# A change to a kernel

A Trainium2 kernel in raw Bass for eight cores. Each change is traced through the code before it is run; then its result is given, and at the end why.

## The inputs

From the reference program:

~~~python
D_MODEL = 1024
BATCH = 1
SEQ = 512
DEPTH = 1
DEC_BATCH = 8
DEC_SEQ = 1
PAST_LEN = 512
PAGE_SIZE = 128
HEAD_DIM = 64
HEADS_PER_GROUP = 4
DIL_GROUPS = ((128, 1), (512, 4), (2048, 16))
N_ATT_GROUPS = len(DIL_GROUPS)
ATT_WIDTH = N_ATT_GROUPS * HEADS_PER_GROUP * HEAD_DIM
ATT_OUT = HEADS_PER_GROUP * HEAD_DIM
QBLOCK = 128
POOL_WINDOWS = (2, 4, 8, 16)
N_POOL_GROUPS = len(POOL_WINDOWS)
POOL_WIDTH = D_MODEL // 2
POOL_GROUP = POOL_WIDTH // N_POOL_GROUPS
POOL_BUF = max(POOL_WINDOWS) - 1
SSM_WIDTH = D_MODEL // 2
SSM_GROUP_CH = 16
SSM_GROUPS = SSM_WIDTH // SSM_GROUP_CH
SSM_STATE = 64
N_BRANCH = 3
IN_COLS = 3 * ATT_WIDTH + POOL_WIDTH + SSM_WIDTH + N_BRANCH * D_MODEL
SPLIT_POINTS = (ATT_WIDTH, 2 * ATT_WIDTH, 3 * ATT_WIDTH,
                3 * ATT_WIDTH + POOL_WIDTH, 3 * ATT_WIDTH + POOL_WIDTH + SSM_WIDTH)
D_FF = ((8 * D_MODEL + 3 * 256 - 1) // (3 * 256)) * 256
ALPHA = (2 * DEPTH) ** 0.25
BETA = (8 * DEPTH) ** -0.25
LN_EPS = 1e-5
~~~

The reference program's inputs, by name, type and shape, before any split over the cores:

~~~text
x_prompt: float32 [1, 512, 1024]
x_sample: float32 [8, 1, 1024]
cache_k_w128: float32 [1, 8, 128, 4, 64]
cache_v_w128: float32 [1, 8, 128, 4, 64]
cache_k_w512: float32 [1, 8, 512, 4, 64]
cache_v_w512: float32 [1, 8, 512, 4, 64]
cache_k_w2048: float32 [1, 8, 512, 4, 64]
cache_v_w2048: float32 [1, 8, 512, 4, 64]
state_pool: float32 [1, 8, 15, 512]
state_ssm_re: float32 [1, 8, 32, 64]
state_ssm_im: float32 [1, 8, 32, 64]
w_in: float32 [1, 1024, 6400]
pool_w: float32 [1, 4, 128, 128]
pool_scale: float32 [1, 512]
ssm_lambda_re: float32 [1, 32, 64]
ssm_lambda_im: float32 [1, 32, 64]
ssm_b_re: float32 [1, 32, 64, 16]
ssm_b_im: float32 [1, 32, 64, 16]
ssm_c_re: float32 [1, 32, 16, 64]
ssm_c_im: float32 [1, 32, 16, 64]
ssm_d: float32 [1, 512]
ssm_log_step: float32 [1, 32]
ssm_w_glu: float32 [1, 512, 512]
w_br_att: float32 [1, 256, 1024]
w_br_pool: float32 [1, 512, 1024]
w_br_ssm: float32 [1, 512, 1024]
w_out: float32 [1, 1024, 1024]
ln1_g: float32 [1, 1024]
ln1_b: float32 [1, 1024]
ffn_w_gate: float32 [1, 1024, 2816]
ffn_w_up: float32 [1, 1024, 2816]
ffn_w_down: float32 [1, 2816, 1024]
ln2_g: float32 [1, 1024]
ln2_b: float32 [1, 1024]
~~~

## The kernel

This version passes the check below. Parts that the changes do not touch are left out, as marked.

~~~python
import math
from contextlib import ExitStack
import numpy as np
import concourse.bass as bass
from concourse import mybir
F32 = mybir.dt.float32
I32 = mybir.dt.int32
ALU = mybir.AluOpType
ACT = mybir.ActivationFunctionType
AX = mybir.AxisListType
P = 128
CORES = 8
D = 1024
SEQ, DEC = 512, 8
KD = D // P
FF = 2816
KF = FF // P
N_GROUPS, HEADS, E = 3, 4, 64
WINDOWS = (128, 512, 2048)
DILATION = (1, 4, 16)
PAST = 512
POOL_W = (2, 4, 8, 16)
PBUF = 15
MIX = 512
ATT = N_GROUPS * HEADS * E
COL_K, COL_V, COL_POOL, COL_SSM, COL_GATE = ATT, 2 * ATT, 3 * ATT, 3 * ATT + MIX, 3 * ATT + 2 * MIX
CH = 8
OWN = SEQ // CH
T = OWN + 1
COLS = SEQ + 1
PARTNER0, OWN0 = SEQ - 2 * OWN, SEQ - OWN
W1 = 2 * OWN + 1
SPLIT = 256
ALPHA = 2.0 ** 0.25
EPS = 1e-5
BIG = 1e30
ROUND = 1.5 * 2.0 ** 23
SLOPE = [[2.0 ** (-8.0 * (HEADS * g + h + 1) / 12) for h in range(HEADS)] for g in range(N_GROUPS)]
KEYS = SEQ + 2 * OWN + OWN
HALF_COLS, QUART = D // 2, D // 4
WIDE = HALF_COLS + QUART
PAIRS = 16
DKEYS = (P, P, PAST // DILATION[2])
DK = sum(DKEYS)
DCOLS = DK + N_GROUPS
TILES = 4
QUAD = P // TILES
KORDER = (0, 4, 1, 5, 2, 6, 3, 7)
FFW = 512
N_FF = -(-FF // FFW)
def group_table():
# ... lines 52 to 55 left out
    out += [("K1", KD, [(win, COL_K + 256 + P * h) for h in range(2)]),
# ... lines 57 to 59 left out
            ("POOL", KD, [(win, COL_POOL + P * g) for g in range(4)])]
    for b, name in ((0, "GA"), (1, "GP"), (2, "GS")):
        out += [(name, KD, [(win, COL_GATE + D * b + P * o) for o in range(8)])]
    for name, w, k in (("BP", "w_br_pool", 4), ("GLU", "ssm_w_glu", 4), ("BA", "w_br_att", 2), ("BS", "w_br_ssm", 4), ("OUT", "w_out", KD)):
# ... lines 64 to 69 left out
GROUPS = group_table()
INDEX = {name: n for n, (name, _, _) in enumerate(GROUPS)}
BLOCKS_OF = {name: k * len(panels) for name, k, panels in GROUPS}
FIRST = {}
for _name, _, _ in GROUPS:
    FIRST[_name] = sum(BLOCKS_OF[n] for n in FIRST)
N_BLOCKS = sum(BLOCKS_OF.values())
CHUNK = 16
N_CHUNKS = N_BLOCKS // CHUNK
assert N_BLOCKS % CHUNK == 0
IN_HALVES = ("Q", "KV2", "GLU")
ROWS = {name: (k, len(panels)) for name, k, panels in GROUPS
        if name in ("GA", "GP", "GS", "BP", "BS", "BA", "OUT", "DN") or name[:2] == "FF"}
TAKEN = {"GA": 6, "GP": 6, "GS": 6}
TAKEN.update({f"FF{i}": 6 for i in range(N_FF)})
TAKEN["DN"] = 18
def k_order(name):
    return KORDER if name == "OUT" or name[:2] == "FF" else tuple(range(ROWS[name][0]))
PANELS, PANEL_OF_CHUNK, TILED_CHUNK, LAST_TILED = {}, {}, {}, {}
TAKEN_CHUNK, LAST_TAKEN = {}, {}
_whole = _halves = 0
for _name, _k, _panels in GROUPS:
    if _name in ROWS:
        assert FIRST[_name] % CHUNK == 0 and BLOCKS_OF[_name] % CHUNK == 0
        for _c in range(FIRST[_name] // CHUNK, (FIRST[_name] + BLOCKS_OF[_name]) // CHUNK):
            TILED_CHUNK[_c] = 1 + max([0, *TILED_CHUNK.values(), *LAST_TILED.values()])
            if _c < (FIRST[_name] + TAKEN.get(_name, 0) * len(_panels)) / CHUNK:
                LAST_TAKEN[_name] = TAKEN_CHUNK[_c] = len(TAKEN_CHUNK) + 1
        if _name == "DN":
            TILED_CHUNK[_c] += 1
        LAST_TILED[_name] = TILED_CHUNK[_c] + (_name in TAKEN and _name != "DN")
    else:
        for _j in range(len(_panels)):
            _whole, _halves = _whole + (_name not in IN_HALVES), _halves + (_name in IN_HALVES)
            for _b in range(_k):
                PANEL_OF_CHUNK[(FIRST[_name] + _j * _k + _b) // CHUNK] = (_whole, _halves)
        PANELS[_name] = (0, _halves) if _name in IN_HALVES else (_whole, 0)
VEC = {}
for _name, _n in (("ln1_g", 8), ("ln1_b", 8), ("ln2_g", 8), ("ln2_b", 8), ("pool_scale", 4), ("ssm_d", 4), ("lam_re", 16),
                  ("lam_im", 16), ("log_step", 16), ("h0_re", 16), ("h0_im", 16), ("rfix", 8)):
    _at = sum(s.stop - s.start for s in VEC.values())
    VEC[_name] = slice(_at, _at + _n)
N_VEC = sum(s.stop - s.start for s in VEC.values())
X_PIECES = 2
X_BLOCKS = KD // X_PIECES
IDLE = {"start": 6, "m": 4, "x1": 4}
AFTER = {"K00": [("bt", 0)], "K01": [("v", 0), ("bt", 1)], "V00": [("v", 1), ("bt", 2)], "K1": [("v", 2)], "Q": [("bt", 3)],
         "KV2": [("v", 3), ("vtok",)], "POOL": [("scores", 0)]}
INSIDE = {("GA", 3): [("scores", 1)], ("GA", 7): [("turn", 0)], ("GP", 3): [("turn", 1), ("dscores",)], ("GP", 7): [("y",)],
          ("GS", 1): [("dturn",)], ("GS", 2): [("pm",)], ("GS", 4): [("pv",)]}
TAKEN_SIDE = {name: n % 2 for n, name in enumerate(TAKEN)}
RING0 = FREE0 = 7
AREAS = {"u": (9, 1), "x": (14, 2), "early": (21, 4)}
LATE_CONSTANTS = 45
def chunk_slots():
    free, slots, n = list(range(RING0)), [], RING0
    starts = {first: count for first, count in AREAS.values()}
    for i in range(N_CHUNKS):
        if i in starts:
            free = list(range(n, n + starts[i])) + free
            n += starts[i]
        slots.append(free.pop(0))
        free.append(slots[-1])
    return slots
def build(nc, io):
    ctx = ExitStack()
    with ctx:
        place = [((nc.sbuf_base + 31) // 32) * 32]
        def region(size):
            where = place[0]
            place[0] += (size + 31) // 32 * 32
            return where
        def at(name, shape, dt=F32, offset=None):
            where = region(4 * int(np.prod(shape[1:]))) if offset is None else offset
            return nc.alloc_sbuf_tensor_at(name, shape, dt, offset=where)
        class Area:
            def __init__(self, size):
                self.start, self.next, self.end = region(size), 0, size
            def at(self, name, shape, dt=F32):
                t = at(name, shape, dt, self.start + self.next)
                self.next += (4 * int(np.prod(shape[1:])) + 31) // 32 * 32
                assert self.next <= self.end, (name, self.next)
                return t
        class Over:
            def __init__(self, start, end):
                self.next, self.end = start, end
            def at(self, name, shape):
                t = at(name, shape, F32, self.next)
                self.next += (4 * int(np.prod(shape[1:])) + 31) // 32 * 32
                assert self.next <= self.end, (name, self.next)
                return t
        ring_slots = [at(f"ring{n}", [P, CHUNK * P]) for n in range(RING0)]
        vec = at("vec", [P, N_VEC])
        ones = at("ones", [P, P])
        small = at("small", [P, 32])
        tg = at("tg", [P, 3, WIDE])
        stat = at("stat", [P, 2, 6])
        rstat = at("rstat", [P, 2, TILES, 6])
        mv = at("mv", [P, 2, 2])
        std_t = at("std_t", [P, 2])
        rstd = at("rstd", [P, 2])
        eye2 = at("eye2", [P, P])
        same = at("same", [P, 2, P])
        mask = at("mask", [P, 2, TILES])
        k_out = tg[:, 2, 0:6 * T].rearrange("p (o t) -> p o t", o=6)
        upool = at("upool", [P, 4, T])
        diff = at("diff", [P, 4, T])
        yp = at("yp", [P, 4, T])
        gel = at("gel", [P, 4, T])
        gtmp = at("gtmp", [P, 4, T])
        both_y = region(4 * 6 * T + 32)
        ys = at("ys", [P, 4, T], F32, both_y)
        ya = at("ya", [P, 2, T], F32, both_y + 4 * 4 * T + 16)
        v_out = at("v_out", [P, 6, T], F32, both_y)
        hfin = at("hfin", [P, 2, PAIRS, 2])
        dsc = at("dsc", [HEADS, DCOLS])
        dbias = at("dbias", [HEADS, DCOLS])
        ring_places = []
        def ring_area(name, where):
            ring_places.extend(where + 4 * CHUNK * P * n for n in range(AREAS[name][1]))
            return where
        u_ssm = at("u_ssm", [P, 4, CH, T], F32, ring_area("u", region(4 * 4 * CH * T)))
        x_t = at("x", [P, KD, COLS], F32, ring_area("x", region(4 * KD * COLS)))
        x = x_t[:, :, :]
        x_own = at("x_own", [P, KD, 5, T])
        u_own = at("u_own", [P, 4, T])
        early = Area(49 * 1024)
        ring_area("early", early.start)
        tail = Over(early.start + 4 * CHUNK * P * AREAS["early"][1], early.start + early.end)
        acc = tail.at("acc", [P, 2, 2 * HALF_COLS])
        g2, b2 = tail.at("g2", [P, WIDE]), tail.at("b2", [P, WIDE])
        ring_slots += [nc.alloc_sbuf_tensor_at(f"ring{RING0 + n}", [P, CHUNK * P], F32, offset=where) for n, where in enumerate(ring_places)]
        par = early.at("par", [P, 34, PAIRS])
        bb = early.at("bb", [P, 2, PAIRS, 16])
        t1 = early.at("t1", [P, 1024])
        t2 = early.at("t2", [P, 1024])
        rot = early.at("rot", [P, 6, 2, PAIRS])
        e = early.at("e", [P, 2, PAIRS, OWN])
        bps = [early.at(f"bp{n}", [P, 2, 4, 16, CH]) for n in range(2)]
        bt = early.at("bt", [P, 2, 4, P])
        ust = [early.at(f"ust{n}", [P, 8, T]) for n in range(4)]
        vsb = early.at("vsb", [P, 4, 2 * T])
        wrot = early.at("wrot", [P, 2, 4, OWN])
        grot = early.at("grot", [P, 2, 4, OWN])
        decay = early.at("decay", [P, 4, OWN])
        hd = early.at("hd", [P, 2, PAIRS])
        cw = at("cw", [P, 2, PAIRS, 32])
        hst = at("hst", [P, 4, 2, 4, T])
        xbar = x_own[:, :, 1:5, :].rearrange("p k g t -> p g k t")
        poolw = at("poolw", [P, 4, P])
        spool = at("spool", [PBUF, MIX])
        sel = at("sel", [PBUF, 4, T])
        ident = at("ident", [P, P])
        q_t = at("q_t", [P, 6, T])
        att = Area(41 * 1024)
        k0, v0 = att.at("k0", [P, 2, COLS]), att.at("v0", [P, 2, COLS])
        k1, v1 = att.at("k1", [P, 2, W1]), att.at("v1", [P, 2, W1])
        k2, v2 = att.at("k2", [P, 2, T]), att.at("v2", [P, 2, T])
        v_tok = att.at("v_tok", [P, 6, 2 * P])
        bias = att.at("bias", [P, 2, KEYS])
        sc = att.at("sc", [P, 2, KEYS])
        pt = att.at("pt", [P, 2, 6 * P])
        kc = att.at("kc", [P, 2, DCOLS])
        cv = att.at("cv", [P, 3, 2 * P])
        qbd = att.at("qbd", [P, N_GROUPS, 2, HEADS])
        vd = att.at("vd", [P, 2, N_GROUPS])
        ptd = att.at("ptd", [P, 3, HEADS])
        late = Over(att.start, att.start + att.end)
        z, wide, m = (late.at(n, [P, WIDE]) for n in ("z", "wide", "m"))
        m_t = late.at("m_t", [P, KD, T])
        xh = late.at("xh", [P, WIDE])
        x1_t = late.at("x1_t", [P, KD, T])
        f_t = late.at("f_t", [P, KF, T])
        yout = late.at("yout", [P, WIDE])
        again = Over(att.start, att.start + 3 * 4 * WIDE)
        ft, fa, fo = (again.at(n, [P, 2, 3 * P]) for n in ("ft", "fa", "fo"))
        assert place[0] <= nc.sbuf_usable_end, place[0]
        ps = ctx.enter_context(nc.psum_tensor("ps", [P, 8, 512], F32))
        sems = {}
        def sem(name):
            if name not in sems:
                sems[name] = ctx.enter_context(nc.semaphore(name))
            return sems[name]
# ... lines 253 to 255 left out
        def wait_tiles(engine, n):
            for q in range(TILES):
                engine.wait_ge(tile_done[q], n)
        def wait_panels(engine, count):
            whole, halves = count
            if whole:
                engine.wait_ge(panel_done, whole)
            if halves:
                for g in range(2):
                    engine.wait_ge(half_done[g], halves)
        def wait_group(engine, name):
            if name in ROWS:
                wait_tiles(engine, LAST_TILED[name])
            else:
                wait_panels(engine, PANELS[name])
        def slot_of(name):
            return INDEX[name] % 2
        def wait_drained(engine, name):
            engine.wait_ge(drained[slot_of(name)], INDEX[name] // 2 + 1)
        def bank(name, n=0):
            return ps[:, 2 * slot_of(name) + n, :]
        def narrow(name, panels, width=T, first=0):
            return bank(name)[:, first:first + panels * width].rearrange("p (o t) -> p o t", o=panels)
        def both_banks(name, width=WIDE):
            return ps[:, 2 * slot_of(name):2 * slot_of(name) + 2, :].rearrange("p b c -> p (b c)")[:, 0:width]
        slots = chunk_slots()
        users = {}
        for i, n in enumerate(slots):
            users.setdefault(n, []).append(i)
        own = x_own[:, :, 0, :]
        def ff_part(name, up):
            if name == f"FF{N_FF - 1}":
                both = ps[:, 2 * slot_of(name):2 * slot_of(name) + 2, 0:2 * P]
                return both[:, :, P * up:P * up + P]
            return both_banks(name).rearrange("p (a s c) -> p a s c", a=3, s=2)[:, :, up, :]
        block = ctx.enter_context(nc.Block())
        @block.sync
        def _(sp):
            def weights(i):
                turn = users[slots[i]].index(i)
                if turn:
                    before = users[slots[i]][turn - 1]
                    if before in TILED_CHUNK:
                        wait_tiles(sp, TILED_CHUNK[before])
                        if before in TAKEN_CHUNK:
                            sp.wait_ge(sem("taken_done"), TAKEN_CHUNK[before])
                    else:
                        wait_panels(sp, PANEL_OF_CHUNK[before])
                elif i == AREAS["u"][0]:
                    for ct in range(4):
                        sp.wait_ge(sem(f"stacked{ct}"), 16 * 8)
                elif i == AREAS["x"][0]:
                    wait_group(sp, "V1")
                    sp.wait_ge(sem("xbar_done"), 1)
                    sp.wait_ge(sem("own_done"), 1)
                elif i == AREAS["early"][0]:
                    sp.wait_ge(sem("h_done"), 4)
                if i == LATE_CONSTANTS:
                    for t, src in ((g2, "g2"), (b2, "b2")):
                        sp.dma_start(t[:, :], io[src]).then_inc(sem("gb_in"), 16)
                sp.dma_start(ring_slots[slots[i]][:, :], io["stream"][i]).then_inc(sem(f"chunk_in{slots[i]}"), 16)
            def stack(ct):
                wait_drained(sp, f"U{ct}")
                sp.wait_ge(sem("stack_zeros"), 1)
                for g in range(8):
                    sp.dma_start(ust[ct][:, g, :], u_ssm[16 * g:16 * g + 16, ct, :, :]).then_inc(sem(f"stacked{ct}"), 16)
            sp.dma_start(vec[:, :], io["vec"]).then_inc(sem("vec_in"), 16)
            weights(0)
            for n in range(X_PIECES):
                sp.dma_start(x[:, X_BLOCKS * n:X_BLOCKS * n + X_BLOCKS, :], io["x"][n]).then_inc(sem(f"x_in{n}"), 16)
            for i in range(1, FREE0):
                weights(i)
            stack(0)
            stack(1)
            weights(FREE0)
            stack(2)
            stack(3)
            for i in range(FREE0 + 1, N_CHUNKS):
                weights(i)
            for n in range(3):
# ... lines 336 to 343 left out
        def _(pool):
            count = [0]
            tt = nc.gpsimd.tensor_tensor
            def link(ins):
                count[0] += 1
                ins.then_inc(sem("pool_seq"), 1)
                pool.wait_ge(sem("pool_seq"), count[0])
            nc.gpsimd.memset(ones[:, :], 1.0)
            nc.gpsimd.memset(small[:, 0:1], EPS)
# ... lines 353 to 377 left out
        def _(pe):
            mm = nc.tensor.matmul
            def tr(out, in_):
                n = in_.partition_size()
                return nc.tensor.transpose(out, in_, ident[0:n, 0:n])
            def moves(name, j, k):
                if name[0] == "U" or name[:2] in ("K0", "V0"):
                    return [(x[:, k, 0:SPLIT], bank(name)[:, 0:SPLIT]), (x[:, k, SPLIT:COLS], bank(name, 1)[:, 0:COLS - SPLIT])]
                if name in ("K1", "V1"):
                    return [(x[:, k, PARTNER0:COLS], bank(name)[:, W1 * j:W1 * j + W1])]
                if name == "POOL":
                    out = bank(name, j // 2)[:, 2 * T * (j % 2):2 * T * (j % 2) + 2 * T]
                    return [(x_own[:, k, 0:j + 2:j + 1, :], out.rearrange("p (n t) -> p n t", n=2))]
                col = gel[:, k, :] if name == "GLU" else own[:, k, :]
                return [(col, bank(name)[:, T * j:T * j + T])]
            def start_group(name):
                n = INDEX[name]
                if n >= 2:
                    pe.wait_ge(drained[n % 2], n // 2)
            def gemm(name, blocks, panels):
                start_group(name)
                for j in range(panels):
                    for k in range(blocks):
                        b = FIRST[name] + j * blocks + k
                        i = b // CHUNK
                        if b % CHUNK == 0:
                            pe.wait_ge(sem(f"chunk_in{slots[i]}"), 16 * (users[slots[i]].index(i) + 1))
                        if name == "U0" and k % X_BLOCKS == 0:
                            pe.wait_ge(sem(f"x_in{k // X_BLOCKS}"), 16)
# ... lines 407 to 422 left out
            def tiled(name):
# ... lines 424 to 435 left out
                for i, k in enumerate(order):
                    b = FIRST[name] + i * panels
                    c = b // CHUNK
                    if b % CHUNK == 0:
                        pe.wait_ge(sem(f"chunk_in{slots[c]}"), 16 * (users[slots[c]].index(c) + 1))
                    if name == "OUT" and i % 4 == 0:
                        pe.wait_ge(sem("mt_act"), 1)
# ... lines 443 to 473 left out
            def residual(name, src):
                for k in range(KD):
                    for g in range(2):
                        q = 2 * (k // 4) + g
                        mm(bank(name)[QUAD * q:QUAD * q + QUAD, P * (k % 4):P * (k % 4) + P], src[:, k, QUAD * g:QUAD * g + QUAD], eye2[:, :],
                           start=k % 4 == 0, stop=False, skip_group_check=True)
                for k in range(KD):
                    q = k // 2
                    mm(bank(name, 1)[QUAD * q:QUAD * q + QUAD, P * (k % 2):P * (k % 2) + P], src[:, k, T - QUAD:T], eye2[:, :],
                       start=k % 2 == 0, stop=False, skip_group_check=True)
            def turn_m():
                pe.wait_ge(sem("m_done"), 1)
                for b in range(2):
                    ins = tr(ps[:, 5, P * b:P * b + P], m[:, HALF_COLS + P * b:HALF_COLS + P * b + P])
                ins.then_inc(sem("m_turned"), 1)
                for n, c in enumerate((4, 6)):
                    pe.wait_ge(sem("m_done"), n + 2)
                    for b in range(2):
                        ins = tr(ps[:, c, P * b:P * b + P], m[:, 2 * P * n + P * b:2 * P * n + P * b + P])
                    ins.then_inc(sem("m_turned"), 1)
            def turn_x():
                pe.wait_ge(sem("xh_done"), 1)
                for b in range(2):
                    ins = tr(ps[:, 5, P * b:P * b + P], xh[:, HALF_COLS + P * b:HALF_COLS + P * b + P])
                ins.then_inc(sem("x_turned"), 1)
                pe.wait_ge(sem("xh_done"), 2)
                for b, c in ((0, 4), (1, 6)):
                    tr(ps[:, c, 0:P], xh[:, P * b:P * b + P]).then_inc(sem("x_turned"), 1)
                wait_drained(pe, "OUT")
                tr(ps[:, 7, 0:P], xh[:, 2 * P:3 * P]).then_inc(sem("x_turned"), 1)
                pe.wait_ge(sem("x1_dve"), 1)
                tr(ps[:, 5, 0:P], xh[:, 3 * P:4 * P]).then_inc(sem("x_turned"), 1)
            def turn_f(i):
                wait_drained(pe, f"FF{i}")
                if i >= 2:
                    pe.wait_ge(sem("ft_done"), i - 1)
                c = 6 + i % 2
                for b in range(3 if i < N_FF - 1 else 2):
                    ins = tr(ps[:, c, P * b:P * b + P], fo[:, i % 2, P * b:P * b + P])
                ins.then_inc(sem("f_turned"), 1)
            def stats(n):
                pe.wait_ge(sem("same_in"), 32)
                pe.wait_ge(sem("stat_done"), n + 1)
                for kind, groups in ((0, 2), (1, TILES)):
                    ins = mm(ps[:, 5, 256 + 32 * kind:256 + 32 * kind + 6 * groups], same[:, kind, :],
                             rstat[:, kind, 0:groups, :].rearrange("p j s -> p (j s)"), start=True, stop=True)
                ins.then_inc(sem("stat_spread"), 1)
            def turn_b(ct):
                pe.wait_ge(sem("powers_done"), ct + 1)
                pe.wait_ge(sem("ident_in"), 16)
                if ct:
                    pe.wait_ge(sem("bt_copied"), ct)
                for n in range(2):
                    for q in range(4):
                        ins = tr(ps[:, 6 + n, P * q:P * q + P], bps[ct % 2][:, n, q, :, :].rearrange("p c s -> p (c s)"))
                ins.then_inc(sem("bt_turned"), 1)
# ... lines 530 to 554 left out
            def scores(hc):
                if hc == 0:
                    pe.wait_ge(sem("vtok_copied"), 1)
                    wait_drained(pe, "KV2")
                    wait_drained(pe, "Q")
                else:
                    pe.wait_ge(sem("scored"), hc)
                for h in range(2):
                    r = slice(64 * h, 64 * h + 64)
                    mm(ps[r, 7, 0:SEQ], q_t[r, hc, 0:OWN], k0[r, hc, 0:SEQ], start=True, stop=True)
                    mm(ps[r, 6, 0:2 * OWN], q_t[r, 2 + hc, 0:OWN], k1[r, hc, 0:2 * OWN], start=True, stop=True)
                    ins = mm(ps[r, 6, 2 * OWN:3 * OWN], q_t[r, 4 + hc, 0:OWN], k2[r, hc, 0:OWN], start=True, stop=True)
                ins.then_inc(sem("s_formed"), 1)
            def turn(hc):
                pe.wait_ge(sem("p_normed"), hc + 1)
                if hc == 0:
                    pe.wait_ge(sem("vtok_copied"), 1)
                else:
                    pe.wait_ge(sem("pt_copied"), hc)
                for kt in range(6):
                    n = OWN if kt == 5 else P
                    ins = tr(ps[0:n, 4 + kt // 4, P * (kt % 4):P * (kt % 4) + P], sc[:, hc, P * kt:P * kt + n])
                ins.then_inc(sem("p_turned"), 1)
            def decode_scores():
                pe.wait_ge(sem("scored"), 2)
                pe.wait_ge(sem("dec_ready"), 1)
                pe.wait_ge(sem("kc_in"), 16)
                c0 = 0
                for g in range(N_GROUPS):
                    for c, n in ((c0, DKEYS[g]), (DK + g, 1)):
                        for hc in range(2):
                            ins = mm(ps[0:HEADS, 6, c:c + n], qbd[:, g, hc, :], kc[:, hc, c:c + n], start=hc == 0, stop=hc == 1)
                    c0 += DKEYS[g]
                ins.then_inc(sem("ds_formed"), 1)
            def decode_turn():
                pe.wait_ge(sem("dp_normed"), 1)
                for kt in range(3):
                    n = P if kt < 2 else DCOLS - 2 * P
                    tr(ps[0:n, 7, HEADS * kt:HEADS * kt + HEADS], dsc[:, P * kt:P * kt + n])
                for hc in range(2):
                    ins = mm(ps[32:32 + N_GROUPS, 7, P + P * hc:2 * P + P * hc], vd[:, hc, :], ident[:, :], start=True, stop=True)
                ins.then_inc(sem("dp_turned"), 1)
            def ssm_out():
                pe.wait_ge(sem("dmax_done"), 1)
                pe.wait_ge(sem("h_done"), 4)
                for ct in range(4):
                    for n in range(2):
                        for q in range(4):
                            ins = mm(ps[32 * q:32 * q + 32, 6, T * ct:T * ct + T], cw[:, n, 4 * ct + q, :], hst[:, ct, n, q, :],
                                     start=n == 0, stop=n == 1)
                            if ct == 3 and n == 1:
                                ins.then_inc(sem("y_formed"), 1)
# ... lines 607 to 625 left out
            def pool_map():
                pe.wait_ge(sem("pt_copied"), 2)
                wait_drained(pe, "POOL")
                pe.wait_ge(sem("poolw_in"), 16)
                for g in range(4):
                    ins = mm(ps[:, 5, T * g:T * g + T], poolw[:, g, :], diff[:, g, :], start=True, stop=True)
                ins.then_inc(sem("pm_formed"), 1)
            def keep_warm(n):
                pe.wait_ge(sem("ones_set"), 1)
                for _ in range(n):
                    mm(ps[:, 6, 0:4 * T], ones[:, :], x_own[:, 0, 0:4, :].rearrange("p g t -> p (g t)"), start=True, stop=True)
            def warm_up():
                pe.wait_ge(sem("ones_set"), 1)
                for _ in range(IDLE["start"]):
                    mm(ps[:, 6, 0:P], ones[:, :], ones[:, :], start=True, stop=True)
# ... lines 641 to 645 left out
            for name, blocks, panels in GROUPS:
# ... lines 647 to 659 left out
                else:
                    gemm(name, blocks, len(panels))
                for s in AFTER.get(name, []):
                    todo[s[0]](*s[1:])
            stats(1)
        @block.scalar
        def _(act):
            A = nc.scalar.activation
            def load(dst, src, name):
                act.dma_start(dst, src).then_inc(sem(name), 16)
# ... lines 670 to 692 left out
            def drain(name):
# ... lines 694 to 700 left out
                    A(u_ssm[:, n, CH - 1, OWN:T], bank(name, 1)[:, COLS - SPLIT - 1:COLS - SPLIT], ACT.Copy)
                    A(u_own[:, n, :], bank(name, 1)[:, OWN0 - SPLIT:COLS - SPLIT], ACT.Copy).then_inc(done, 1)
                elif name[:2] in ("K0", "V0"):
                    dst, n = {"K": k0, "V": v0}[name[0]], int(name[-1])
                    A(dst[:, n, 0:SPLIT], bank(name)[:, 0:SPLIT], ACT.Copy)
                    A(dst[:, n, SPLIT:COLS], bank(name, 1)[:, 0:COLS - SPLIT], ACT.Copy).then_inc(done, 1)
                elif name in ("K1", "V1"):
                    A((k1 if name == "K1" else v1)[:, :, :], narrow(name, 2, W1), ACT.Copy).then_inc(done, 1)
                elif name == "KV2":
                    A(k2[:, :, :], narrow(name, 2), ACT.Copy)
                    A(v2[:, :, :], narrow(name, 2, T, 2 * T), ACT.Copy).then_inc(done, 1)
                elif name == "Q":
                    A(q_t[:, :, :], narrow(name, 6), ACT.Copy).then_inc(done, 1)
                elif name == "POOL":
                    both = ps[:, 2 * slot_of(name):2 * slot_of(name) + 2, 0:4 * T].rearrange("p b (g w) -> p b g w", g=2)
                    A(upool[:, :, :].rearrange("p (b g) t -> p b g t", g=2), both[:, :, :, 0:T], ACT.Copy)
                    A(diff[:, :, :].rearrange("p (b g) t -> p b g t", g=2), both[:, :, :, T:2 * T], ACT.Copy).then_inc(done, 1)
                elif name[0] == "G" and name != "GLU":
                    A(tg[:, "APS".index(name[1]), :], both_banks(name), ACT.Tanh, scale=0.5).then_inc(done, 1)
                elif name == "GLU":
                    A(gtmp[:, :, :], narrow(name, 4), ACT.Tanh, scale=0.25).then_inc(done, 1)
            def bt_copy(ct):
                act.wait_ge(sem("bt_turned"), ct + 1)
                if ct:
                    for g in range(2):
                        act.wait_ge(sem(f"v_formed{g}"), ct)
                A(bt[:, :, :, :].rearrange("p n q s -> p n (q s)"), ps[:, 6:8, :], ACT.Copy).then_inc(sem("bt_copied"), 1)
            def v_copy(ct):
                for g in range(2):
                    act.wait_ge(sem(f"v_formed{g}"), ct + 1)
                if ct:
                    act.wait_ge(sem("v_used"), ct)
                A(vsb[:, :, :].rearrange("p (b q) c -> p b (q c)", b=2), ps[:, 4:6, 0:4 * T], ACT.Copy).then_inc(sem("v_copied"), 1)
            def vtok_copy():
                act.wait_ge(sem("vtok_turned"), 1)
                A(v_tok[:, 0:4, :].rearrange("p (b k) c -> p b (k c)", b=2), ps[:, 4:6, :], ACT.Copy)
                A(v_tok[:, 4, :], ps[:, 6, 0:2 * P], ACT.Copy)
                A(v_tok[0:OWN, 5, :], ps[0:OWN, 6, 2 * P:4 * P], ACT.Copy).then_inc(sem("vtok_copied"), 1)
            def exp(hc):
                act.wait_ge(sem("max_done"), hc + 1)
                A(sc[:, hc, :], sc[:, hc, :], ACT.Exp, bias=small[:, 4 + hc:5 + hc], scale=E ** -0.5,
                  accum_out=small[:, 8 + hc:9 + hc]).then_inc(sem("exp_done"), 1)
            def turned(hc):
                act.wait_ge(sem("p_turned"), hc + 1)
                A(pt[:, hc, 0:4 * P], ps[:, 4, :], ACT.Copy)
                A(pt[:, hc, 4 * P:5 * P], ps[:, 5, 0:P], ACT.Copy)
                A(pt[0:OWN, hc, 5 * P:6 * P], ps[0:OWN, 5, P:2 * P], ACT.Copy).then_inc(sem("pt_copied"), 1)
            def decode_exp():
                act.wait_ge(sem("dmax_done"), 1)
                A(dsc[:, :], dsc[:, :], ACT.Exp, bias=small[0:HEADS, 12:13], scale=E ** -0.5,
                  accum_out=small[0:HEADS, 13:14]).then_inc(sem("dexp_done"), 1)
            def decode_turned():
                act.wait_ge(sem("dp_turned"), 1)
                n = DCOLS - 2 * P
                A(ptd[:, 0:2, :], ps[:, 7, 0:2 * HEADS].rearrange("p (k h) -> p k h", k=2), ACT.Copy)
                A(ptd[0:n, 2, :], ps[0:n, 7, 2 * HEADS:3 * HEADS], ACT.Copy)
                A(cv[32:32 + N_GROUPS, 2, :], ps[32:32 + N_GROUPS, 7, P:3 * P], ACT.Copy).then_inc(sem("dp_copied"), 1)
            def ya_copy():
                act.wait_ge(sem("pv_formed"), 2)
                act.wait_ge(sem("kv_sent"), 32)
                A(ya[:, :, :], ps[:, 4, 0:2 * T].rearrange("p (o t) -> p o t", o=2), ACT.Copy).then_inc(sem("ya_done"), 1)
            def gelu():
                act.wait_ge(sem("gel_in"), 1)
                A(gtmp[:, :, :], gtmp[:, :, :], ACT.Tanh, scale=math.sqrt(2 / math.pi)).then_inc(sem("gel_tanh"), 1)
            def std(n):
                A(small[:, 16:17], small[:, 0:1], ACT.Sqrt)
                act.wait_ge(sem("var_done"), n + 1)
                A(std_t[:, :], mv[:, :, 1], ACT.Sqrt, bias=small[:, 0:1]).then_inc(sem("std_done"), 1)
            def m_copy():
                act.wait_ge(sem("m_turned"), 2)
                A(m_t[:, :, 0:OWN].rearrange("p (h b) t -> p b h t", h=2)[:, 0:2],
                  ps[:, 4, 0:2 * P].rearrange("p (b h t) -> p b h t", b=2, h=2), ACT.Copy).then_inc(sem("mt_act"), 1)
            def x1_copy():
                for b, c in ((0, 4), (2, 7)):
                    act.wait_ge(sem("x_turned"), b + 2)
                    for h in range(2):
                        k = 4 * h + b
                        g, s = (vec[:, VEC[f"ln1_{v}"]][:, k:k + 1] for v in "gb")
                        ins = A(x1_t[:, k, 0:OWN], ps[:, c, OWN * h:OWN * h + OWN], ACT.Identity, bias=s, scale=g)
                    ins.then_inc(sem("x1_act"), 1)
            def f_tanh(i):
                name = f"FF{i}"
                wait_group(act, name)
                if i >= 2:
                    wait_drained(act, f"FF{i - 2}")
                src = ff_part(name, 0)
                dst = ft[:, i % 2, 0:src.shape[1] * P].rearrange("p (a c) -> p a c", c=P)
                A(dst, src, ACT.Tanh, scale=0.5).then_inc(sem("f_tanh"), 1)
# ... lines 789 to 800 left out
            def send_kv():
                for n, name in enumerate(("out_k", "out_v")):
                    act.wait_ge(sem("kv_packed"), n + 1)
                    act.dma_start(io[name], (k_out, v_out)[n][:, :, :]).then_inc(sem("kv_sent"), 16)
            def send_rest():
                wait_drained(act, "POOL")
                act.dma_start(io["out_pool"], upool[:, :, :]).then_inc(sem("pool_sent"), 16)
                act.wait_ge(sem("h_done"), 4)
                act.dma_start(io["out_h"], hfin[:, :, :, :]).then_inc(sem("h_sent"), 16)
            for step in ("U0", (loads, 0), "U1", (loads, 1), "U2", (loads, 2), "U3", (loads, 3), "K00", (bt_copy, 0), "K01", (v_copy, 0),
                         (bt_copy, 1), "V00", (v_copy, 1), (bt_copy, 2), "V01", "K1", (v_copy, 2), "V1", "Q", (bt_copy, 3), "KV2", (v_copy, 3),
                         (vtok_copy,), "POOL", (exp, 0), (exp, 1), "GA", (send_kv,), (turned, 0), (turned, 1), (decode_exp,),
                         "GP", (gelu,), (send_rest,), (decode_turned,), (ya_copy,), "GS", "GLU"):
                if isinstance(step, str):
# ... lines 815 to 825 left out
            std(1)
            act.wait_ge(sem("kv_sent"), 32)
            act.wait_ge(sem("pool_sent"), 16)
            act.wait_ge(sem("h_sent"), 16)
        @block.vector
        def _(dve):
            V = nc.vector
            count = [0]
            told = {}
            def link(ins):
                count[0] += 1
                ins.then_inc(sem("dve_seq"), 1)
                dve.wait_ge(sem("dve_seq"), count[0])
            def tell(ins, name):
                told[name] = told.get(name, 0) + 1
                ins.then_inc(sem(name), 1)
                dve.wait_ge(sem(name), told[name])
            def cmul(out_r, out_i, a, s_r, s_i, conj, u, w, part):
                tt = V.tensor_tensor
                tt(u, a, s_r, ALU.mult)
                link(tt(w, a, s_i, ALU.mult))
                tt(out_r, part(u, 0), part(w, 1), ALU.add if conj else ALU.subtract)
                link(tt(out_i, part(u, 1), part(w, 0), ALU.subtract if conj else ALU.add))
            LR, LI, ST, MAG, RED, RHALF, SIN, SHALF = range(8)
            (TMP, TMP2, TMP3, COS, CFR, CFI, LBR, LBI, L2R, L2I, L4R, L4I, L8R, L8I, PR, PI, A8, TH, KI, NUM, NUM2,
             W1_, W2_, W3_, W4_) = range(8, 33)
            def v(n):
                return par[:, n, :]
            def cmul_par(out, a, b, conj):
                s_r, s_i = (v(b + n).unsqueeze(1).broadcast_to([P, 2, PAIRS]) for n in range(2))
                cmul(v(out), v(out + 1), par[:, a:a + 2, :], s_r, s_i, conj, par[:, W1_:W1_ + 2, :], par[:, W3_:W3_ + 2, :],
                     lambda x, n: x[:, n, :])
            def tt(out, a, b, op):
                link(V.tensor_tensor(v(out), v(a), v(b), op))
            def unit_square():
                both = par[:, PR:PR + 2, :]
                V.tensor_tensor(par[:, TMP:TMP + 2, :], both, both, ALU.mult)
                tt(TMP3, PR, PI, ALU.mult)
                V.tensor_tensor(v(PR), v(TMP), v(TMP2), ALU.subtract)
                link(V.tensor_scalar(v(PI), v(TMP3), 2.0, None, ALU.mult))
                link(V.tensor_tensor(par[:, TMP:TMP + 2, :], both, both, ALU.mult))
                tt(TMP, TMP, TMP2, ALU.add)
                link(V.tensor_scalar(v(TMP), v(TMP), -0.5, 1.5, ALU.mult, ALU.add))
                link(V.tensor_tensor(both, both, v(TMP).unsqueeze(1).broadcast_to([P, 2, PAIRS]), ALU.mult))
            def params():
                def ts(out, a, s1, s2, o1, o2):
                    link(V.tensor_scalar(v(out), v(a), s1, s2, o1, o2))
                def stt(out, a, s, b, o1, o2):
                    link(V.scalar_tensor_tensor(v(out), v(a), s, v(b), o1, o2))
                def exp(out, a):
                    ts(a, a, -87.0, 88.0, ALU.max, ALU.min)
                    ts(TMP, a, math.log2(math.e), ROUND, ALU.mult, ALU.add)
                    ts(TMP, TMP, -ROUND, None, ALU.add, ALU.bypass)
                    stt(TMP2, TMP, -0.693359375, a, ALU.mult, ALU.add)
                    stt(TMP2, TMP, 2.12194440e-4, TMP2, ALU.mult, ALU.add)
                    ts(TMP3, TMP2, 1 / 5040.0, None, ALU.mult, ALU.bypass)
                    for d in (720.0, 120.0, 24.0, 6.0, 2.0, 1.0):
                        stt(TMP3, TMP3, 1 / d, TMP2, ALU.add, ALU.mult)
                    link(V.tensor_scalar(v(KI).bitcast(I32), v(TMP), 127.0, 2.0 ** 23, ALU.add, ALU.mult))
                    stt(out, TMP3, 1.0, KI, ALU.add, ALU.mult)
# ... lines 886 to 942 left out
            def rotations():
                for k in range(6):
                    link(V.tensor_copy(rot[:, k, :, :], par[:, PR:PR + 2, :]))
                    if k < 5:
                        unit_square()
# ... lines 948 to 960 left out
            def scan(ct):
                aq = slice(4 * ct, 4 * ct + 4)
                link(V.tensor_copy(decay[:, :, :], par[:, A8, aq].unsqueeze(2).broadcast_to([P, 4, OWN])))
                link(V.memset(decay[:, :, 0:1], 0.0))
                dve.wait_ge(sem("v_copied"), ct + 1)
                w1, w2 = (x[:, 0:8 * OWN].rearrange("p (n q c) -> p n q c", n=2, q=4) for x in (t1, t2))
                e_r, e_i = (e[:, n, aq, :].unsqueeze(1).broadcast_to([P, 2, 4, OWN]) for n in range(2))
                both = vsb[:, :, :].rearrange("p q (n c) -> p n q c", n=2)
                h = hst[:, ct]
                V.tensor_tensor(h[:, :, :, OWN:T], hd[:, :, aq].unsqueeze(3), both[:, :, :, OWN:T], ALU.add)
                cmul(wrot[:, 0], wrot[:, 1], both[:, :, :, 0:OWN], e_r, e_i, True, w1, w2, lambda x, n: x[:, n])
                for n in range(2):
                    ins = V.tensor_tensor_scan(grot[:, n].rearrange("p q c -> p (q c)"), decay[:, :, :].rearrange("p q c -> p (q c)"),
                                               wrot[:, n].rearrange("p q c -> p (q c)"), 0.0, ALU.mult, ALU.add)
                tell(ins, "v_used")
                cmul(h[:, 0, :, 0:OWN], h[:, 1, :, 0:OWN], grot[:, :, :, :], e_r, e_i, False, w1, w2, lambda x, n: x[:, n])
                tell(V.tensor_copy(hfin[:, :, aq, :], h[:, :, :, OWN - 1:T]), "h_done")
            def scores(hc):
                dve.wait_ge(sem("s_formed"), hc + 1)
                V.tensor_tensor(sc[:, hc, 0:SEQ], ps[:, 7, :], bias[:, hc, 0:SEQ], ALU.add)
                tell(V.tensor_tensor(sc[:, hc, SEQ:KEYS], ps[:, 6, 0:KEYS - SEQ], bias[:, hc, SEQ:KEYS], ALU.add), "scored")
                link(V.reduce_max(small[:, 2 + hc:3 + hc], sc[:, hc, :], AX.X))
                tell(V.tensor_scalar(small[:, 4 + hc:5 + hc], small[:, 2 + hc:3 + hc], -E ** -0.5, None, ALU.mult), "max_done")
            def normalise(hc):
                dve.wait_ge(sem("exp_done"), hc + 1)
                link(V.reciprocal(small[:, 6 + hc:7 + hc], small[:, 8 + hc:9 + hc]))
                tell(V.tensor_scalar(sc[:, hc, :], sc[:, hc, :], small[:, 6 + hc:7 + hc], None, ALU.mult), "p_normed")
            def decode():
                r = slice(0, HEADS)
                dve.wait_ge(sem("ds_formed"), 1)
                link(V.tensor_tensor(dsc[:, :], ps[r, 6, 0:DCOLS], dbias[:, :], ALU.add))
                link(V.reduce_max(small[r, 11:12], dsc[:, :], AX.X))
                tell(V.tensor_scalar(small[r, 12:13], small[r, 11:12], -E ** -0.5, None, ALU.mult), "dmax_done")
                dve.wait_ge(sem("dexp_done"), 1)
                link(V.reciprocal(small[r, 14:15], small[r, 13:14]))
                tell(V.tensor_scalar(dsc[:, :], dsc[:, :], small[r, 14:15], None, ALU.mult), "dp_normed")
            def gelu():
                dve.wait_ge(sem("y_formed"), TILES)
                for ct in range(4):
                    c = VEC["ssm_d"].start + ct
                    ins = V.scalar_tensor_tensor(gel[:, ct, :], u_own[:, ct, :], vec[:, c:c + 1], ps[:, 6, T * ct:T * ct + T],
                                                 ALU.mult, ALU.add)
                link(ins)
                link(V.tensor_tensor(gtmp[:, :, :], gel[:, :, :], gel[:, :, :], ALU.mult))
                link(V.tensor_scalar(gtmp[:, :, :], gtmp[:, :, :], 0.044715, 1.0, ALU.mult, ALU.add))
                tell(V.tensor_tensor(gtmp[:, :, :], gtmp[:, :, :], gel[:, :, :], ALU.mult), "gel_in")
                dve.wait_ge(sem("gel_tanh"), 1)
                tell(V.scalar_tensor_tensor(gel[:, :, :], gtmp[:, :, :], 1.0, gel[:, :, :], ALU.add, ALU.mult), "gel_done")
            def pool_scale():
                dve.wait_ge(sem("pm_formed"), 1)
                s = vec[:, VEC["pool_scale"]].unsqueeze(2).broadcast_to([P, 4, T])
                V.tensor_tensor(yp[:, :, :], ps[:, 5, 0:4 * T].rearrange("p (o t) -> p o t", o=4), s, ALU.mult).then_inc(sem("yp_done"), 1)
            def glu():
                wait_drained(dve, "GLU")
                tell(V.scalar_tensor_tensor(ys[:, :, :], gtmp[:, :, :], 1.0, gel[:, :, :], ALU.add, ALU.mult), "ys_done")
            def branch(name):
                wait_group(dve, name)
                n = "APS".index(name[1])
                wait_drained(dve, ("GA", "GP", "GS")[n])
                done = drained[slot_of(name)]
                if name == "BP":
                    dve.wait_ge(sem("pv_formed"), 2)
                    dve.wait_ge(sem("kv_sent"), 32)
                    V.scalar_tensor_tensor(z[:, :], tg[:, n, :], 1.0, both_banks(name), ALU.add, ALU.mult).then_inc(done, 1)
                    wait_drained(dve, name)
                if name == "BA":
                    V.scalar_tensor_tensor(wide[:, :], tg[:, n, :], 1.0, both_banks(name), ALU.add, ALU.mult).then_inc(done, 1)
                    wait_drained(dve, name)
                    link(V.tensor_tensor(z[:, :], wide[:, :], z[:, :], ALU.add))
                if name == "BS":
                    for i, part in enumerate(PARTS):
                        ins = V.scalar_tensor_tensor(wide[:, part], tg[:, n, part], 1.0, both_banks(name)[:, part], ALU.add, ALU.mult)
                        if i < 2:
                            link(ins)
# ... lines 1035 to 1038 left out
            PARTS = (slice(HALF_COLS, WIDE), slice(0, QUART), slice(QUART, HALF_COLS))
            def decode_column(ready, src, dst):
                dve.wait_ge(sem(ready), 1)
                view = src.rearrange("p (b q r) -> p q b r", b=2, q=TILES)[:, :, :, QUAD - 1]
                return view, dst[:, :, T - 1].rearrange("p (q b) -> p q b", q=TILES)
            def m_copy():
                view, dst = decode_column("m_turned", ps[:, 5, 0:2 * P], m_t)
                V.tensor_copy(dst, view).then_inc(sem("mt_dve"), 1)
                dve.wait_ge(sem("m_turned"), 3)
                V.tensor_copy(m_t[:, :, 0:OWN].rearrange("p (h b) t -> p b h t", h=2)[:, 2:4],
                              ps[:, 6, 0:2 * P].rearrange("p (b h t) -> p b h t", b=2, h=2)).then_inc(sem("mt_dve"), 1)
            def moments(n, name):
                dve.wait_ge(sem("same_in"), 32)
                wait_group(dve, name)
                V.bn_stats(stat[:, 0, :], bank(name)[:, 0:HALF_COLS])
                link(V.bn_stats(stat[:, 1, :], bank(name, 1)[:, 0:QUART]))
                tell(V.tensor_tensor(rstat[:, :, :, :], stat[:, :, :].unsqueeze(2).broadcast_to([P, 2, TILES, 6]),
                                     mask[:, :, :].unsqueeze(3).broadcast_to([P, 2, TILES, 6]), ALU.mult), "stat_done")
                dve.wait_ge(sem("stat_spread"), n + 1)
                V.bn_aggr(mv[:, 0, :], ps[:, 5, 256:256 + 12])
                tell(V.bn_aggr(mv[:, 1, :], ps[:, 5, 288:288 + 24]), "var_done")
            def inverse(n):
                dve.wait_ge(sem("std_done"), n + 1)
                link(V.reciprocal(rstd[:, :], std_t[:, :]))
# ... lines 1063 to 1084 left out
            def swiglu(i):
                name = f"FF{i}"
                dve.wait_ge(sem("f_tanh"), i + 1)
                wait_group(dve, name)
                gate, up = ff_part(name, 0), ff_part(name, 1)
                a = gate.shape[1]
                t_, s_, o_ = (t[:, i % 2, 0:a * P].rearrange("p (a c) -> p a c", c=P) for t in (ft, fa, fo))
                link(V.scalar_tensor_tensor(s_, t_, 1.0, gate, ALU.add, ALU.mult))
                if i >= 2:
                    dve.wait_ge(sem("f_turned"), i - 1)
                V.tensor_tensor(o_, s_, up, ALU.mult).then_inc(drained[slot_of(name)], 1)
            def take(name, first, last):
                blocks, panels = ROWS[name]
                n, side, src = P * panels, TAKEN_SIDE[name], {"D": f_t, "F": x1_t, "G": own}[name[0]]
                if name == "GA":
                    dve.wait_ge(sem("own_done"), 1)
                for i, k in list(enumerate(k_order(name)))[first:last]:
                    b = FIRST[name] + i * panels
                    c = b // CHUNK
                    if b % CHUNK == 0 or i == first:
                        dve.wait_ge(sem(f"chunk_in{slots[c]}"), 16 * (users[slots[c]].index(c) + 1))
                    if name == "DN" and k % 4 == 0:
                        dve.wait_ge(sem("ft_done"), k // 4 + 1)
                    w = ring_slots[slots[c]][:, P * (b % CHUNK):P * (b % CHUNK) + n]
                    out, token = acc[:, side, 0:n], src[:, k, T - 1:T]
                    if i == 0:
                        older = list(TAKEN).index(name) - 2
                        if older >= 0:
                            wait_group(dve, list(TAKEN)[older])
                        ins = V.tensor_scalar(out, w, token, None, ALU.mult)
                    else:
                        ins = V.scalar_tensor_tensor(out, w, token, out, ALU.mult, ALU.add)
                    if (b + panels) % CHUNK == 0 or i == TAKEN[name] - 1:
                        tell(ins, "taken_done")
                    else:
# ... lines 1120 to 1134 left out
                def step(s):
                    c = P * (s % 4) + OWN * (s // 4)
                    return x[:, :, c:c + OWN]
                def total(g, w=slice(0, OWN)):
                    return xbar[:, g, :, w]
# ... lines 1140 to 1212 left out
        at = 0
# ... lines 1214 to 1232 left out
def build_program(nc):
    shapes = {"stream": [N_CHUNKS, P, CHUNK * P], "x": [X_PIECES, P, X_BLOCKS, COLS], "vec": [P, N_VEC], "b": [P, 2, PAIRS, 16],
              "c": [P, 2, PAIRS, 32], "ident": [P, P], "spool": [PBUF, MIX], "sel": [PBUF, 4, T],
              "poolw": [P, 4, P], "bias": [P, 2, KEYS], "dbias": [HEADS, DCOLS], "kc": [P, 2, DK], "cv": [P, 3, 2 * P],
              "same": [P, 2, P], "mask": [P, 2, TILES], "g2": [P, WIDE], "b2": [P, WIDE]}
    outs = {"out_k": [P, 6, T], "out_v": [P, 6, T], "out_pool": [P, 4, T], "out_h": [P, 2, PAIRS, 2], "out_y": [P, HALF_COLS],
            "out_yd": [TILES, QUART]}
    io = {n: nc.dram_tensor(n, s, F32, kind="ExternalInput").ap() for n, s in shapes.items()}
    io.update({n: nc.dram_tensor(n, s, F32, kind="ExternalOutput").ap() for n, s in outs.items()})
    build(nc, io)
def by_feature(a, rows=P):
    a = np.asarray(a)
    if a.ndim == 1:
        return a.reshape(-1, rows).T
    return a.T.reshape(-1, rows, a.shape[0]).transpose(1, 0, 2)
# ... lines 1248 to 1253 left out
    def pairs(s):
        return np.asarray(s).reshape(PAIRS, P).T
# ... lines 1256 to 1270 left out
    keys, values = [], np.zeros((P, 3, 2 * P), np.float32)
# ... lines 1272 to 1281 left out
def weight_stream(a):
    blocks = []
    for name, k, panels in GROUPS:
        if name in ROWS:
            by_panel = [a[w][0][:, c:c + P].reshape(k, 1, P, P) for w, c in panels]
            blocks.append(np.concatenate(by_panel, axis=1)[list(k_order(name))].reshape(-1, P, P))
        else:
            for w, c in panels:
                blocks.append(a[w][0][:, c:c + P].reshape(k, P, P))
    s = np.concatenate(blocks).reshape(N_CHUNKS, CHUNK, P, P)
    return np.ascontiguousarray(s.transpose(0, 2, 1, 3).reshape(N_CHUNKS, P, CHUNK * P))
# ... lines 1293 to 1300 left out
    def joined(name):
        return np.stack([r.results[c][name] for c in range(CORES)])
    def tokens(t):
        t = t.transpose(3, 0, 2, 1).reshape(T, CORES, -1)
        return t[:OWN].reshape(SEQ, -1), t[OWN]
# ... lines 1306 to 1323 left out
~~~

## The check

Each version is built for the chip and then run in the instruction-level simulator with its race detector on. The run must end, and the outputs must be finite and agree with the reference within bounds. A version can fail by a data race, a semaphore race, a deadlock, NaN or inf, wrong values, a read of memory that it has not written, or a refusal by the build. The simulator fills memory that was never written with NaN and refuses most reads of bytes that still belong to an earlier tile. The race detector takes semaphore waits and drains, with what follows from them, as order. Queue order serves between TensorE's matmuls and transposes, except in the row-tile case below; on another engine it does not order a compute instruction's write after an earlier compute instruction's read, whatever the distance. It also counts as data races, when nothing orders them, two engines on one PSUM bank and 32-partition quadrant, reads included; two matmuls from different row tiles of one tiling mode into one bank and quadrant; and two Pool instructions in which different Q7 cores both read or both write the same 16 partitions, the cores being counted from each operand's start partition. A wait on an engine's compute instruction covers its earlier compute instructions. Most reads of SBUF or PSUM bytes last written under another tensor's name are refused, padding included.

## Change 1, to the kernel above

~~~diff
--- before.py
+++ after.py
@@ -118,8 +118,10 @@
 INSIDE = {("GA", 3): [("scores", 1)], ("GA", 7): [("turn", 0)], ("GP", 3): [("turn", 1), ("dscores",)], ("GP", 7): [("y",)],
           ("GS", 1): [("dturn",)], ("GS", 2): [("pm",)], ("GS", 4): [("pv",)]}
 TAKEN_SIDE = {name: n % 2 for n, name in enumerate(TAKEN)}
-RING0 = FREE0 = 7
-AREAS = {"u": (9, 1), "x": (14, 2), "early": (21, 4)}
+RING0 = 7
+BRIEF = {"tg": 7, "sc": 8}
+FREE0 = RING0 + len(BRIEF)
+AREAS = {"u": (9, 1), "x": (15, 2), "early": (21, 4)}
 LATE_CONSTANTS = 45
 def chunk_slots():
     free, slots, n = list(range(RING0)), [], RING0
@@ -128,9 +130,13 @@
         if i in starts:
             free = list(range(n, n + starts[i])) + free
             n += starts[i]
-        slots.append(free.pop(0))
-        free.append(slots[-1])
+        if i in BRIEF.values():
+            slots.append(BRIEF_SLOT + list(BRIEF.values()).index(i))
+        else:
+            slots.append(free.pop(0))
+            free.append(slots[-1])
     return slots
+BRIEF_SLOT = RING0 + sum(count for _, count in AREAS.values())
 def build(nc, io):
     ctx = ExitStack()
     with ctx:
@@ -162,7 +168,8 @@
         vec = at("vec", [P, N_VEC])
         ones = at("ones", [P, P])
         small = at("small", [P, 32])
-        tg = at("tg", [P, 3, WIDE])
+        tg_place = region(4 * 3 * WIDE)
+        tg = at("tg", [P, 3, WIDE], F32, tg_place)
         stat = at("stat", [P, 2, 6])
         rstat = at("rstat", [P, 2, TILES, 6])
         mv = at("mv", [P, 2, 2])
@@ -171,12 +178,13 @@
         eye2 = at("eye2", [P, P])
         same = at("same", [P, 2, P])
         mask = at("mask", [P, 2, TILES])
-        k_out = tg[:, 2, 0:6 * T].rearrange("p (o t) -> p o t", o=6)
         upool = at("upool", [P, 4, T])
         diff = at("diff", [P, 4, T])
         yp = at("yp", [P, 4, T])
-        gel = at("gel", [P, 4, T])
-        gtmp = at("gtmp", [P, 4, T])
+        both_gel = region(4 * 8 * T)
+        gel = at("gel", [P, 4, T], F32, both_gel)
+        gtmp = at("gtmp", [P, 4, T], F32, both_gel + 4 * 4 * T)
+        k_out = at("k_out", [P, 6, T], F32, both_gel)
         both_y = region(4 * 6 * T + 32)
         ys = at("ys", [P, 4, T], F32, both_y)
         ya = at("ya", [P, 2, T], F32, both_y + 4 * 4 * T + 16)
@@ -227,8 +235,11 @@
         k2, v2 = att.at("k2", [P, 2, T]), att.at("v2", [P, 2, T])
         v_tok = att.at("v_tok", [P, 6, 2 * P])
         bias = att.at("bias", [P, 2, KEYS])
+        sc_place = att.start + att.next
         sc = att.at("sc", [P, 2, KEYS])
         pt = att.at("pt", [P, 2, 6 * P])
+        ring_slots += [nc.alloc_sbuf_tensor_at(f"brief_{name}", [P, CHUNK * P], F32, offset=where)
+                       for name, where in (("tg", tg_place), ("sc", sc_place))]
         kc = att.at("kc", [P, 2, DCOLS])
         cv = att.at("cv", [P, 3, 2 * P])
         qbd = att.at("qbd", [P, N_GROUPS, 2, HEADS])
@@ -716,6 +727,8 @@
                     A(upool[:, :, :].rearrange("p (b g) t -> p b g t", g=2), both[:, :, :, 0:T], ACT.Copy)
                     A(diff[:, :, :].rearrange("p (b g) t -> p b g t", g=2), both[:, :, :, T:2 * T], ACT.Copy).then_inc(done, 1)
                 elif name[0] == "G" and name != "GLU":
+                    if name == "GA":
+                        wait_panels(act, PANEL_OF_CHUNK[BRIEF["tg"]])
                     A(tg[:, "APS".index(name[1]), :], both_banks(name), ACT.Tanh, scale=0.5).then_inc(done, 1)
                 elif name == "GLU":
                     A(gtmp[:, :, :], narrow(name, 4), ACT.Tanh, scale=0.25).then_inc(done, 1)
@@ -976,6 +989,8 @@
                 cmul(h[:, 0, :, 0:OWN], h[:, 1, :, 0:OWN], grot[:, :, :, :], e_r, e_i, False, w1, w2, lambda x, n: x[:, n])
                 tell(V.tensor_copy(hfin[:, :, aq, :], h[:, :, :, OWN - 1:T]), "h_done")
             def scores(hc):
+                if hc == 0:
+                    wait_panels(dve, PANEL_OF_CHUNK[BRIEF["sc"]])
                 dve.wait_ge(sem("s_formed"), hc + 1)
                 V.tensor_tensor(sc[:, hc, 0:SEQ], ps[:, 7, :], bias[:, hc, 0:SEQ], ALU.add)
                 tell(V.tensor_tensor(sc[:, hc, SEQ:KEYS], ps[:, 6, 0:KEYS - SEQ], bias[:, hc, SEQ:KEYS], ALU.add), "scored")
@@ -996,6 +1011,7 @@
                 tell(V.tensor_scalar(dsc[:, :], dsc[:, :], small[r, 14:15], None, ALU.mult), "dp_normed")
             def gelu():
                 dve.wait_ge(sem("y_formed"), TILES)
+                dve.wait_ge(sem("kv_sent"), 32)
                 for ct in range(4):
                     c = VEC["ssm_d"].start + ct
                     ins = V.scalar_tensor_tensor(gel[:, ct, :], u_own[:, ct, :], vec[:, c:c + 1], ps[:, 6, T * ct:T * ct + T],
~~~

### Trace

1. The hunks, in order.
 - Constants: `RING0 = 7`, `BRIEF = {"tg": 7, "sc": 8}`, `FREE0 = RING0 + len(BRIEF)`, and `AREAS` with "u" still at (9, 1), "x" moved from 14 to 15, "early" at 21.
 - `chunk_slots`: chunks 7 and 8 get slots from `BRIEF_SLOT` and never enter `free`.
 - `tg` gets an explicit place, `tg_place`.
 - `k_out` leaves `tg[:, 2]` and goes over `gel`/`gtmp`, which now share `both_gel`.
 - `sc_place` is recorded, and two tensors `brief_tg` and `brief_sc` are appended to `ring_slots`.
 - The ScalarE drain of GA waits on the panels of chunk 7.
 - VectorE `scores(0)` waits on the panels of chunk 8.
 - VectorE `gelu` waits on `kv_sent` >= 32.

2. Slot numbers. `ring_slots` starts with 7 entries, then gains one per entry of `ring_places`: 1 for u, 2 for x, 4 for early, so indices 7 to 13. The brief pair comes after, at 14 and 15. `BRIEF_SLOT` = 7 + (1 + 2 + 4) = 14. Chunk 7 takes 14 (`brief_tg`) and chunk 8 takes 15 (`brief_sc`). The indices agree.

3. `chunk_slots` by hand.
 - i = 0..6 take slots 0..6, and `free` returns to [0..6].
 - i = 7 and 8 take 14 and 15, with `free` unchanged.
 - i = 9 is the start of "u": `free` = [7, 0..6], so the chunk takes 7.
 - i = 10..14 take 0..4.
 - i = 15 starts "x": `free` = [8, 9, 5, 6, 7, 0, 1, 2, 3, 4], so 15 takes 8 and 16 takes 9. Chunks 17, 18, 19, 20 take 5, 6, 7, 0.
 - i = 21 starts "early": 21..24 take 10..13, and 25 takes 1.

 Each area's first chunk number equals the key tested in `weights`. Chunk 16 has no branch of its own, but the sync engine reaches it only after chunk 15's waits.

4. Bytes. A chunk needs 16 * 128 * 4 = 8192 per partition. `tg` has 3 * 768 * 4 = 9216, so `brief_tg` fits. `sc` has 2 * 704 * 4 = 5632 and `pt` behind it has 2 * 768 * 4 = 6144, so `brief_sc` covers all of `sc` and 2560 bytes of `pt`. `k_out` needs 6 * 65 * 4 = 1560 of the 2080 in `both_gel`. `gel` and `gtmp` formerly took 1056 each after rounding, so the total falls by 32 bytes. No space refusal arises from these hunks.

5. The sync engine's issue order, run with the new FREE0 = 9. The lines are:
 `for i in range(1, FREE0): weights(i)`, then `stack(0)`, `stack(1)`, `weights(FREE0)`, `stack(2)`, `stack(3)`, then `for i in range(FREE0 + 1, N_CHUNKS)`.
 - `weights(1)` to `weights(8)`: every slot is on its first use, so `turn` is 0, and none of 1..8 is an area start. They issue without waiting.
 - `stack(0)`: waits for U0's drain, then issues eight DMAs, `stacked0` reaching 128.
 - `stack(1)`: likewise, `stacked1` reaching 128.
 - `weights(9)`: does it wait for anything?

6. `weights(9)` in detail. `users[7]` begins with 9, so `turn` = 0 and the `elif i == AREAS["u"][0]` branch is tested: 9 == 9 holds. It runs `for ct in range(4): sp.wait_ge(sem(f"stacked{ct}"), 16 * 8)`. The waits for `stacked0` and `stacked1` are met. The wait for `stacked2` needs 128.

7. Who raises `stacked2`? The printed increment is in `stack(ct)`: eight DMAs of 16 each, exactly the 128 asked for. `stack(2)` is the line after `weights(FREE0)` on the same engine. The sync engine executes its stream in program order and, as the Trainium skill's DMA page states, a semaphore wait happens on the issuing sequencer before dispatch. The sync engine therefore sits at `stacked2 >= 128` and never issues the DMAs that would raise it.

8. Could an unseen line supply it? `loads`, run by ScalarE after each U group, is left out, as are parts of the Pool code. The wait of 16 * 8 is fully accounted for by the eight DMAs in `stack`. In the earlier version the same line was reached at `weights(9)` inside the last loop: FREE0 was 7, so `weights(7)` had a slot reused from chunk 0, then came `stack(2)` and `stack(3)`, then `weights(8)` and `weights(9)`. Those calls raised `stacked2` and `stacked3` before the wait. Raising FREE0 to 9 has made the free-standing `weights` call coincide with the "u" start. The diff does not alter the calls or their order.

9. The consequence elsewhere: chunks 10 onwards are never loaded, and `ust[2]` and `ust[3]` are never filled. TensorE eventually stops at a `chunk_in` wait for a chunk beyond 8 or at work that depends on those stacks; ScalarE and VectorE stop behind it. No engine can release sync.

10. The remaining places, briefly.
 - `brief_tg`: with `k_out` out of `tg`, the first printed write of `tg` is the GA tanh, which now follows the panels of chunk 7. That closes the write after TensorE's reads for every later gate on ScalarE too, since its waits persist along its stream.
 - `brief_sc`: `sc` is first written in VectorE `scores(0)`, behind chunk 8's panels. `pt` is written in `turned`, behind `p_turned`, which follows `p_normed` and so `scores(0)`; order carries over.
 - `k_out` over `gel`: it is sent by `send_kv`, and VectorE `gelu` writes `gel` only after `kv_sent` reaches 32. ScalarE issues `send_kv` before its own `gelu`, so that wait has no cycle of its own. The packing of `k_out` lies in lines left out; `send_kv` waits on `kv_packed` for it.
 - The added waits need panel counters raised by TensorE alone, so they form no cycle by themselves.

11. Weighing. The slot arithmetic, the overlays and the three new guards hold on the printed lines. The fault is the sync order: `weights(9)` demands all four `stacked` semaphores before `stack(2)` and `stack(3)` are issued by the same engine. It is met on every schedule, early in the run, and nothing printed before it races or reads unwritten bytes. The forecast is a deadlock, with sync held at `stacked2`.

Verdict before the run: it deadlocks (chance of passing: 3 in 100).

### Result

The version was refused by the build.

~~~text
AssertionError: SBUF tensor gtmp_72 offset=76016 not aligned to 32
  line 1314, in kernel: build_program(nc)
  line 1258, in build_program: build(nc, io)
  line 186, in build: gtmp = at("gtmp", [P, 4, T], F32, both_gel + 4 * 4 * T)
  line 150, in at: return nc.alloc_sbuf_tensor_at(name, shape, dt, offset=where)
~~~

## Trying a fix

The message refuses `gtmp` (`gtmp_72`): offset 76016 is 16 bytes past a multiple of 32. `region` returns multiples of 32, but the change puts `gtmp` at `both_gel + 4 * 4 * T`, and 4 * 4 * 65 = 1040 = 32 * 32 + 16. Step 4 counted bytes but not this boundary. The repair has to add 16 to the offset, as the printed `ya` does, and enlarge the region: 1056 + 1040 = 2096 exceeds 2080. The build stopped before any run, so the deadlock of steps 6 and 7 still stands behind it. `weights(9)` needs `stacked2` and `stacked3` at 128, which `stack(2)` and `stack(3)` raise later on the same engine. Moving `weights(FREE0)` behind both calls keeps the brief slots and the area's guard. The other new places, `tg_place`, `sc_place` and `both_gel` itself, are multiples of 32.

~~~diff
--- before.py
+++ after.py
@@ -182,7 +182,7 @@
         diff = at("diff", [P, 4, T])
         yp = at("yp", [P, 4, T])
-        both_gel = region(4 * 8 * T)
+        both_gel = region(4 * 8 * T + 32)
         gel = at("gel", [P, 4, T], F32, both_gel)
-        gtmp = at("gtmp", [P, 4, T], F32, both_gel + 4 * 4 * T)
+        gtmp = at("gtmp", [P, 4, T], F32, both_gel + 4 * 4 * T + 16)
         k_out = at("k_out", [P, 6, T], F32, both_gel)
         both_y = region(4 * 6 * T + 32)
@@ -339,7 +339,7 @@
             stack(0)
             stack(1)
-            weights(FREE0)
             stack(2)
             stack(3)
+            weights(FREE0)
             for i in range(FREE0 + 1, N_CHUNKS):
                 weights(i)
~~~

`gtmp` now starts 1056 bytes into a region of 2112, the same total as the two old tensors, so the space returns to the earlier amount. All 32 stack DMAs are issued before chunk 9 waits for them, and chunks 0 to 8 are already issued for TensorE. The remaining risk lies in left-out lines: an early use of `tg`, `sc` or `pt`, or the place where `k_out` is packed. A pass is the likelier outcome. Chance of passing: 78 in 100.

The patched version passed the check.

The run confirms that the patched version builds and passes (it was not run on a chip). The 16 bytes cure the start of `gtmp`. No run tested the reordering alone, and the deadlock it removes was found by reading. The move adds no wait and takes away only a place that chunk 9 could not use. `FREE0 = 8` would also put `weights(9)` behind all four stacks.

## Why change 1 failed

It is stricter than the Trainium skill's SBUF page, which asks only for a multiple of the element size. Before the change `gel` and `gtmp` were placed without an offset, so `region` rounded each size up and kept both starts aligned.

On a chip. The build refuses this version, so no program exists and nothing reaches a chip.

The trace in hindsight. Step 4 missed the fault: its sums are right, but it weighed sizes alone. It recorded that `gel` and `gtmp` "formerly took 1056 each after rounding" and concluded that no space refusal arises, without asking what the rounding was for. The printed `ya`, with its added 16, and the `at` methods of `Area` and `Over`, which round to 32, showed the need.

Steps 5 to 8 describe a cycle that the failing version does contain, but the build stops first, so it was not the result to forecast. Step 9 starts the unloaded chunks one too late: the DMA of chunk 9 comes after the same wait, so chunk 9 would not be loaded either. The last line of step 10 says that the added waits need panel counters alone, which is false of one of the three: the wait in VectorE `gelu` is on `kv_sent`, which the two DMAs of `send_kv` raise. Step 11 is false where it says that the overlays hold, since `gtmp` has no legal start, and its forecast of a deadlock fails because the build refuses the version before any run.

The patched version raises all four `stacked` semaphores before `weights(9)` waits for them. Its pass agrees with the reading of the cycle but does not prove it, as the failing order was never run with an aligned `gtmp`.

To carry over. When a change replaces an allocator's own placement with a hand-computed SBUF offset, take the offset modulo the 32 bytes that the allocator rounds to, and compare it with any neighbouring overlay that adds padding.
